# A change to a kernel

A Trainium2 kernel in raw Bass. Each change is traced through the code before it is run; then its result is given, and at the end why.

## The inputs

From the reference program:

~~~python
D_MODEL = 1024
BATCH = 1
SEQ = 256
DEPTH = 2
GRID_W = 64
CTX_LEN = 256
EPS = 1e-6
POOL_WIDTH = 512
POOL_WINDOWS = (2, 4, 8, 16)
POOL_GROUP = POOL_WIDTH // len(POOL_WINDOWS)
HY_WIDTH = 512
HY_EMB = 33
HY_BANDS = (HY_EMB - 1) // 2
HY_FILTER_HIDDEN = 64
MLA_HEADS = 8
QK_NOPE = 64
QK_ROPE = 32
QK_DIM = QK_NOPE + QK_ROPE
V_HEAD = 64
Q_LORA = 384
KV_LORA = 256
MLA_SCALE = QK_DIM ** -0.5
ROPE_BASE = 10000.0
Q_BLOCK = 128
D_FF = 4 * D_MODEL
N_BRANCH = 3
N_MOD = 6
OFF_POOL = 0
OFF_HY = OFF_POOL + POOL_WIDTH
OFF_Q = OFF_HY + 3 * HY_WIDTH
OFF_KV = OFF_Q + Q_LORA
OFF_GATE = OFF_KV + KV_LORA + QK_ROPE
D_IN = OFF_GATE + N_BRANCH * D_MODEL
kernel_name = 'hybrid_pool_hyena_mla_prefix_dit'
~~~

The reference program's inputs, by name, type and shape:

~~~text
x: float32 [1, 256, 1024]
c: float32 [1, 1024]
ctx: float32 [1, 256, 1024]
c_ctx: float32 [1024]
w_mod: float32 [2, 1024, 6144]
b_mod: float32 [2, 6144]
norm1_g: float32 [2, 1024]
norm2_g: float32 [2, 1024]
w_in: float32 [2, 1024, 5792]
pool_w: float32 [2, 4, 128, 128]
pool_scale: float32 [2, 512]
pool_out: float32 [2, 512, 1024]
hy_conv_w: float32 [2, 3, 1536]
hy_conv_b: float32 [2, 1536]
hy_f_w1: float32 [2, 33, 64]
hy_f_b1: float32 [2, 64]
hy_f_freq1: float32 [2, 64]
hy_f_w2: float32 [2, 64, 64]
hy_f_b2: float32 [2, 64]
hy_f_freq2: float32 [2, 64]
hy_f_w3: float32 [2, 64, 1024]
hy_decay: float32 [2, 2, 512]
hy_bias: float32 [2, 512]
hy_out: float32 [2, 512, 1024]
q_norm_g: float32 [2, 384]
w_uq: float32 [2, 384, 768]
kv_norm_g: float32 [2, 256]
w_ukv: float32 [2, 256, 1024]
w_o: float32 [2, 512, 1024]
w_out: float32 [2, 1024, 1024]
w_ff1: float32 [2, 1024, 4096]
w_ff2: float32 [2, 4096, 1024]
final_g: float32 [1024]
~~~

## The kernel

This version passes the check below. Parts that the changes do not touch are left out, as marked.

~~~python
import numpy as np
import concourse.bass as bass
from concourse import mybir
# ... lines 4 to 10 stand in the diff
T = SEQ + CTX
DEPTH = 2
EPS = 1e-6
POOL_WINDOWS = (2, 4, 8, 16)
# ... lines 15 to 19 left out
NOPE = 64
ROPE = 32
# ... lines 22 to 36 left out
SLOTS = 4
AHEAD = 3
MOD_FIRST = 2 * KB
PAIR_SLOTS = 4
WAVE = 4
WAVE_BANKS = (2, 3, 0, 1)
MOD_SLOTS = 2
MOD_COLS = D // 4
PAD = 8
NFREQ = 2 * SEQ // 2
SHIFT = 48
ROOM = 64
def _phases():
    out = []
    for layer in range(DEPTH):
        first = layer == 0
        def with_mods(pattern):
            return pattern if first else pattern.replace("m", "").replace("t", "")
        out += [(layer, *p) for p in [
            ("q", "MMM"), ("kv", "MM"), ("kpe", "M"),
            ("gate_c0", "MMMM"),
# ... lines 58 to 70 stand in the diff
BANKS_OF = {"wo": 2, "pool_out": 2, "hy_out": 2, "ff2a": 0.5, "ff2b": 0.5, "uq": 2, "ukv": 4, "pool_w": 4}
class Phase:
    def __init__(self, layer, name, pattern, g0, act0, dve0, part0):
        self.layer, self.name = layer, name
        self.g0, self.act0, self.dve0, self.part0 = g0, act0, dve0, part0
        self.per_unit = max(1, BANKS_OF.get(name, 1))
        self.mains = pattern.count("M")
        self.parts = (self.per_unit - 1) * self.mains
        self.results = int(self.mains * BANKS_OF.get(name, 1))
        self.after = [[] for _ in range(self.mains)]
# ... lines 81 to 87 stand in the diff
        j = -1
        for kind in pattern:
            if kind == "M":
# ... lines 91 to 113 stand in the diff
        if name in BY_ACT:
            act += p.results
        else:
            dve += p.results
# ... lines 118 to 126 stand in the diff
    for kind, i in order:
        if kind == "main":
            before = i - SLOTS - AHEAD
            key = at["main", before] + 0.25 if before >= 0 else -1.0 + i / 1000
# ... lines 131 to 137 stand in the diff
        keys.append((key, len(keys), kind, i))
    loads = [(kind, i) for _, _, kind, i in sorted(keys)]
    first = [("pair", 0), ("main", 0), ("main", 1), ("pair", 1), ("main", 2), ("main", 3), ("pair", 2), ("pair", 3),
             ("pair", 4), ("pair", 5), ("main", 4), ("pair", 6), ("pair", 7), ("main", 5)]
# ... lines 142 to 150 stand in the diff
LOADS = load_order(ORDER)
_COLS, _AT = {}, 0
for _name, _n in [("c", 2 * KB), ("gain", 4 * KB * 2), ("final_g", KB), ("pool_scale", DEPTH * 4),
                  ("conv_w", DEPTH * 3 * 3 * HYB), ("conv_b", DEPTH * 3 * HYB), ("hy_bias", DEPTH * HYB),
# ... lines 155 to 168 left out
def backbone(nc, x_in, units_in, pairs_in, mod_units_in, params_in, consts_in, fwd_in, inv_in, counts_in, emb_in, f_w12_in,
             f_w3_in, decay_in, filt_scratch, out):
    F, R = mybir.dt.float32, mybir.dt.float32r
    ALU, ACT, AX = mybir.AluOpType, mybir.ActivationFunctionType, mybir.AxisListType
    ctx = ExitStack()
    with ctx:
        def alloc(scope, name, shape, dt=F):
            return scope.enter_context(nc.sbuf_tensor(name, [128, *shape], dt))
        def by_layer(scope, name, blocks, shifts):
            room = alloc(scope, name, (blocks * T + ROOM,), R)
            return [room[:, at:at + blocks * T].rearrange("p (k t) -> p k t", t=T) for at in shifts]
        def sem(name):
# ... lines 181 to 186 stand in the diff
        raw = alloc(ctx, "raw", (SLOTS, 1024))
        wh = alloc(ctx, "wh", (SLOTS, 1024), R)
        wl = alloc(ctx, "wl", (SLOTS, 1024), R)
        sq_sum = alloc(ctx, "sq_sum", (T,))
        sq = alloc(ctx, "sq", (2, T))
        rstd = alloc(ctx, "rstd", (T,))
# ... lines 193 to 197 left out
        scales = alloc(ctx, "scales", (4, KB, 2))
# ... lines 199 to 203 left out
        def param(name, *shape):
            at, n = _COLS[name]
# ... lines 206 to 212 left out
        final_g = param("final_g")
        pool_scale = param("pool_scale", DEPTH, 4)
# ... lines 215 to 226 left out
        KBYTE = 256
# ... lines 228 to 257 left out
        with ExitStack() as s:
            alloc(s, "pad_n", (16 * KBYTE,))
            normed = alloc(s, "normed", (KB, T))
# ... lines 261 to 264 left out
        with ExitStack() as s:
# ... lines 266 to 268 left out
            fh_of = by_layer(s, "fh", 4, (0, SHIFT))
# ... lines 270 to 276 left out
        with ExitStack() as s:
# ... lines 278 to 280 left out
            padded = alloc(s, "padded", (4, 2, SEQ + 2 * PAD))
            sums = alloc(s, "sums", (2, 2, SEQ + 2 * PAD))
            uh = alloc(s, "uh", (4, T), R)
# ... lines 284 to 286 left out
        with ExitStack() as s:
# ... lines 288 to 298 left out
            mixh_of, mixl_of = ([v.rearrange("p a b -> p (a b)").rearrange("p (s c t) -> p s c t", s=2, t=SEQ) for v in at]
                                for at in (fh_of, fl_of))
            mix = sq[:, :, :].rearrange("p a b -> p (a b)").rearrange("p (c t) -> p c t", t=SEQ)
        with ExitStack() as s:
            hid_h_of = by_layer(s, "hid_h", 16, (0, SHIFT))
# ... lines 304 to 316 stand in the diff
        sine_in_s, f_w3_in_s, ftab_in_s = sem("sine_inputs_loaded"), sem("f_w3_loaded"), sem("ftab_loaded")
        decay_in_s = sems("decay_loaded")
        unit_loaded = sems("unit_loaded", SLOTS)
        hi_ready, lo_ready = sem("weight_hi_ready"), sem("weight_lo_ready")
        unit_done = sem("unit_multiplied")
        part_done = sem("part_multiplied")
        act_bank_free = sem("act_bank_free")
        dve_bank_free = sem("dve_bank_free")
        pair_loaded = sems("pair_loaded", PAIR_SLOTS)
        pair_done, pair_copied, pair_turned = sem("pair_multiplied"), sem("pair_rows_copied"), sem("pair_rows_turned")
        pair_added, pair_ready = sem("pair_added"), sem("pair_ready")
        x_squared, x_full = sem("x_squared"), sem("x_full_ready")
        x_paired_pool, x_paired_dve = sem("x_paired_by_gpsimd"), sem("x_paired_by_vector")
        mod_loaded = sems("mod_unit_loaded", MOD_SLOTS)
        gap_loaded = sem("gap_units_loaded")
        mod_done = sem("mod_unit_multiplied")
        mod_copied = sem("mod_rows_copied")
        mod_turned = sem("mod_rows_turned")
        mod_ready = sem("mod_ready")
# ... lines 336 to 339 left out
        normed_dve, normed_pool = sem("normed_by_vector"), sem("normed_by_gpsimd")
        x_hi, x_split = sem("x_hi_ready"), sem("x_split")
        dve_step = sem("dve_step")
        pool_step = sem("pool_step")
        act_step = sem("act_step")
        f_pre, f_arg_ready, f_sin = sem("f_pre"), sem("f_arg_ready"), sem("f_sin")
        f_env, f_parts, f_abs, f_summed = (sem(n) for n in ("f_env", "f_parts", "f_abs", "f_summed"))
        f_saved = [sems("f_saved_0", 5), sems("f_saved_1", 1) * 5]
        f_taps, f_weighted, f_l1, f_l1_ready = sem("f_taps"), sem("f_weighted"), sem("f_l1"), sem("f_l1_ready")
        f_spec, f_copied = sem("f_spec"), sem("f_copied")
        lat_sq_ready = sems("lat_sq_ready")
        lat_sumsq, lat_std, lat_rstd = sems("lat_sumsq"), sems("lat_std"), sems("lat_rstd")
        kpe_rotated, kpe_ready, kpe_spread = sem("kpe_rotated"), sem("kpe_ready"), sems("kpe_spread")
        q_ctx_ready = sem("q_ctx_ready")
        qpe_rotated, q_ready = sem("qpe_rotated"), sem("q_ready")
# ... lines 355 to 357 left out
        y_hi, y_split = sems("y_hi"), sems("y_split")
        counts_loaded, pool_mean, u_hi, u_split = (sems(n) for n in ("counts_loaded", "pool_mean", "u_hi", "u_split"))
        pads_clear, pool_hi = sems("pads_clear"), sems("pool_hi")
# ... lines 361 to 366 stand in the diff
            return [(0, slice(0, SEQ)), (1, slice(SEQ, T))] if layer == 0 else [(0, slice(0, SEQ))]
        def drained(layer, name, count=None):
            p = PHASES[layer, name]
            return 2 + (p.act0 if name in BY_ACT else p.dve0) + (p.results if count is None else count)
# ... lines 371 to 377 stand in the diff
            return 4 + v % 2
        def vectors_ready(engine, count):
            engine.wait_ge(mod_ready, count - MOD_FIRST // KB)
        def unit_width(g):
            return UNIT_WIDTHS.get(g, 1024)
        def wait_result(engine, p, j, i):
            if i == p.per_unit - 1:
                engine.wait_ge(unit_done, p.g0 + j + 1)
# ... lines 386 to 389 left out
        def gate_drained(layer, b, m):
            return drained(layer, f"gate_{b}0", m + 1)
        def by_stream(v):
            return v.rearrange("p (s t) -> p s t", t=SEQ)
        NORM_T = (T, T, T, SEQ, SEQ)
# ... lines 395 to 399 left out
        BY_POOL = (3, 7)
        def await_normed(engine, v, m):
            if v < 2 * DEPTH:
                engine.wait_ge(normed_dve, KB * v + m + 1)
            elif m in BY_POOL:
# ... lines 405 to 414 stand in the diff
            sp.dma_start(params[:, :], params_in).then_inc(params_in_s, 16)
            for c in range(4):
                sp.dma_start(h[:, 2 * c:2 * c + 2, :], x_in[:, 2 * c:2 * c + 2, :]).then_inc(h_in_s[c], 16)
            for kind, i in LOADS:
                if kind == "main":
                    if i >= SLOTS:
                        sp.wait_ge(lo_ready, i - SLOTS + 1)
                    n = unit_width(i)
                    sp.dma_start(raw[:, i % SLOTS, 0:n], units_in[i, :, 0:n]).then_inc(unit_loaded[i % SLOTS], 16)
                elif kind == "pair":
                    if i >= PAIR_SLOTS:
                        sp.wait_ge(pair_done, i - PAIR_SLOTS + 1)
                    sp.dma_start(pair_slots[i % PAIR_SLOTS], pairs_in[i]).then_inc(pair_loaded[i % PAIR_SLOTS], 16)
                else:
                    if i in GAP_SLOTS:
# ... lines 430 to 436 stand in the diff
                    else:
# ... lines 438 to 447 stand in the diff
            def chained(instruction):
                steps[0] += 1
                instruction.then_inc(pool_step, 1)
                pool.wait_ge(pool_step, steps[0])
# ... lines 452 to 457 left out
            for c in range(2):
                pool.wait_ge(x_squared, 2 * c + 2)
                pool.tensor_tensor(normed[:, 2 * c, :], normed[:, 2 * c, :], normed[:, 2 * c + 1, :], ALU.add).then_inc(x_paired_pool, 1)
            pool.wait_ge(pair_loaded[1], 16)
            pool.dma_start(ftab0[:, :, :], fwd_in).then_inc(ftab_in_s, 16)
            def squares(v, layer=None, name=None):
                n = NORM_T[v]
                for m in range(KB - 1):
                    pool.wait_ge(dve_bank_free, drained(layer, name, m + 1))
                    if m == 0:
                        pool.tensor_tensor(sq_sum[:, 0:n], h[:, 0, 0:n], h[:, 0, 0:n], ALU.mult).then_inc(squares_added, 1)
                        continue
                    pool.tensor_tensor(sq[:, m % 2, 0:n], h[:, m, 0:n], h[:, m, 0:n], ALU.mult).then_inc(h_squared, 1)
                    if m == KB - 2:
                        continue
                    pool.wait_ge(h_squared, squared_before(v) + m)
                    pool.wait_ge(squares_added, added_before(v) + m)
# ... lines 475 to 487 stand in the diff
                    pool.wait_ge(dve_bank_free, drained(layer, name, m + 1))
                    pool.tensor_tensor(y[:, m, 0:n], y[:, m, 0:n], gated[:, m % 2, 0:n], ALU.add).then_inc(y_added[layer], 1)
            def filter_parts(f):
# ... lines 491 to 515 left out
            for layer in range(DEPTH):
                n = width(layer)
                ns = n // SEQ
# ... lines 519 to 529 left out
                for g, w in enumerate(POOL_WINDOWS):
# ... lines 531 to 534 left out
                    for b in range(g + 1):
                        length -= step
                        dst = sums[:, b % 2, 0:ns, :]
# ... lines 538 to 540 left out
                    at = PAD - w // 2
# ... lines 542 to 565 left out
        def _(act):
            steps = [0]
            def chained(instruction):
                steps[0] += 1
                instruction.then_inc(act_step, 1)
                act.wait_ge(act_step, steps[0])
            def split(g):
                if g >= UNITS:
                    return
                if g >= SLOTS:
                    act.wait_ge(unit_done, g - SLOTS + 1)
                act.wait_ge(unit_loaded[g % SLOTS], 16 * (g // SLOTS + 1))
                n = unit_width(g)
                act.activation(wh[:, g % SLOTS, 0:n], raw[:, g % SLOTS, 0:n], ACT.Copy).then_inc(hi_ready, 1)
# ... lines 580 to 583 left out
            def copy_mod(v):
                act.wait_ge(mod_done, KB * (v + 1) - MOD_FIRST)
                if v > MOD_FIRST // KB:
                    act.wait_ge(mod_turned, v - MOD_FIRST // KB)
                act.activation(mod_rows[:, :], ps[:, mod_bank(v), 0:MOD_COLS], ACT.Copy).then_inc(mod_copied, 1)
            def hi_copy(dst, src, wait, value, signal):
                act.wait_ge(wait, value)
                act.activation(dst, src, ACT.Copy).then_inc(signal, 1)
            def std(v):
                n = NORM_T[v]
                if v:
# ... lines 595 to 602 stand in the diff
                if v == 0:
                    act.wait_ge(pair_ready, m + 1)
                for s in range(NORM_T[v] // SEQ):
                    t = slice(s * SEQ, (s + 1) * SEQ)
                    last = act.activation(normed[:, m, t], normed[:, m, t], ACT.Identity, bias=mods[:, shift, m, s:s + 1],
                                          scale=scales[:, v, m, s:s + 1])
                last.then_inc(x_full, 1)
            def norm_hi(v, m):
                act.wait_ge(x_full, KB * v + m + 1)
                n = NORM_T[v]
                act.activation(xh_of[v // 2][:, m, 0:n], normed[:, m, 0:n], ACT.Copy).then_inc(x_hi, 1)
# ... lines 614 to 629 left out
            def straight(layer, name):
                p = PHASES[layer, name]
                for j in range(p.mains):
                    split(p.g0 + j + AHEAD)
                    yield j, p
                    mod_events(p, j)
# ... lines 636 to 661 left out
            def lat_square(layer, i, bank, g, nt):
                act.wait_ge(unit_done, g + 1)
                act.activation(lat_sq[:, i, 0:nt], ps[:, bank, 0:nt], ACT.Square).then_inc(lat_sq_ready[layer], 1)
# ... lines 665 to 688 left out
            split(WAVE)
# ... lines 690 to 692 left out
            split(WAVE + 1)
            first_square_of(2)
            filter_copy(0, 2)
            first_square_of(3)
# ... lines 697 to 703 stand in the diff
            for i in range(5):
                filter_copy(1, i)
            for layer in range(DEPTH):
                n = width(layer)
                ns = n // SEQ
                if layer:
                    i = 0
                    for name, nt in (("q", n), ("kv", T)):
                        for j, p in straight(layer, name):
                            lat_square(layer, i, 2 + (p.dve0 + j) % 2, p.g0 + j, nt)
# ... lines 714 to 717 left out
                act.activation(rq[:, 0:n], ps[:, 4, 0:n], ACT.Sqrt, bias=eps[:, 0:1], scale=1.0 / QL).then_inc(lat_std[layer], 1)
                act.wait_ge(lat_sumsq[layer], 2)
                act.activation(rkv[:, :], ps[:, 5, :], ACT.Sqrt, bias=eps[:, 0:1], scale=1.0 / KVL).then_inc(lat_std[layer], 1)
                act.wait_ge(lat_sumsq[layer], 3)
                act.activation(small[:, 4:8], ps[:, 7, 0:4], ACT.Sqrt, bias=eps[:, 0:1], scale=1.0 / KVL).then_inc(lat_std[layer], 1)
# ... lines 723 to 741 left out
                for jb, (hd, s) in enumerate(jobs):
# ... lines 743 to 747 left out
                    for half in range(2 if jobs[jb][1] == 0 else 1):
                        act.activation(probs_t[jb % 3][:, 2 * half:2 * half + 2, :],
                                       ps[:, 6 + half, :].rearrange("p (k q) -> p k q", q=SEQ), ACT.Copy).then_inc(pt_act[layer], 1)
                for _ in straight(layer, "wo"):
                    pass
                for j, p in straight(layer, "pool"):
                    act.wait_ge(unit_done, p.g0 + j + 1)
                    act.wait_ge(pads_clear[layer], 2)
# ... lines 756 to 769 stand in the diff
                    pass
                for j, p in straight(layer, "hy"):
                    third, i = divmod(j, HYB)
                    act.wait_ge(unit_done, p.g0 + j + 1)
                    if third == 1 and i:
                        act.wait_ge(zv_ready[layer], i)
                    if third == 0 and i == 0:
                        act.wait_ge(dve_bank_free, drained(layer, "pool_w"))
                    dst = (z[:, i, 0:n], conv_v[:, 0:n], x0[:, i, 0:n])[third]
                    act.activation(dst, ps[:, 2 + (p.dve0 + j) % 2, 0:n], ACT.Identity, bias=conv_b[:, layer, j:j + 1],
                                   scale=conv_w[:, layer, 1, j:j + 1]).then_inc(conv_mid[layer], 1)
                for tb in range(2 * ns):
                    act.wait_ge(z_transposed[layer], tb + 1)
                    act.activation(z_t[:, tb, :], ps[:, 6 + tb % 2, :], ACT.Copy).then_inc(z_copied[layer], 1)
# ... lines 784 to 799 left out
                for half in "ab":
                    r0 = 16 * (2 * layer + (half == "b"))
                    def hidden_hi(i, r0=r0, n=n):
                        act.wait_ge(relu2_ready, r0 + i + 3)
                        act.activation(hid_h_of[layer][:, i, 0:n], relu2[:, i % 2, 0:n], ACT.Copy).then_inc(hid_hi, 1)
                    for j, p in straight(layer, "ff1" + half):
                        act.wait_ge(unit_done, p.g0 + j + 1)
                        act.wait_ge(relu2_ready, r0 + j + 1)
                        act.activation(relu[:, j % 2, 0:n], ps[:, (p.act0 + j) % 2, 0:n], ACT.Relu).then_inc(act_bank_free, 1)
# ... lines 809 to 816 stand in the diff
            steps = [0]
            def chained(instruction):
                steps[0] += 1
                instruction.then_inc(dve_step, 1)
                dve.wait_ge(dve_step, steps[0])
# ... lines 822 to 831 left out
            def add_mod(v):
                dve.wait_ge(mod_turned, v + 1 - MOD_FIRST // KB)
# ... lines 834 to 836 left out
            def loop(layer, name, drain=None):
                p = PHASES[layer, name]
                for j in range(p.mains):
                    split(p.g0 + j + AHEAD)
                    if drain is not None:
                        drain(p, j)
                    mod_events(p, j)
            def straight(layer, name):
                p = PHASES[layer, name]
                first_bank = 0 if name in BY_ACT else 2
                r0 = p.act0 if name in BY_ACT else p.dve0
                for j in range(p.mains):
                    split(p.g0 + j + AHEAD)
                    for i in range(p.per_unit):
                        wait_result(dve, p, j, i)
                        yield j, i, p, first_bank + (r0 + j * p.per_unit + i) % 2
                    mod_events(p, j)
            def norm_rstd(v):
                n = NORM_T[v]
                dve.wait_ge(std_ready, v + 1)
                dve.reciprocal(rstd[:, 0:n], rstd[:, 0:n]).then_inc(rstd_ready, 1)
                dve.wait_ge(rstd_ready, v + 1)
            def norm_by_rstd(v, m):
                n = NORM_T[v]
                dve.tensor_tensor(normed[:, m, 0:n], h[:, m, 0:n], rstd[:, 0:n], ALU.mult).then_inc(normed_dve, 1)
            def norm_lo(v, m):
                n = NORM_T[v]
                dve.wait_ge(x_hi, KB * v + m + 1)
                dve.tensor_tensor(xl_of[v // 2][:, m, 0:n], normed[:, m, 0:n], xh_of[v // 2][:, m, 0:n].bitcast(F), ALU.subtract).then_inc(x_split, 1)
            def norm(v):
                shift = VECTORS * (v // 2) + 3 * (v % 2)
                vectors_ready(dve, shift + 2)
                chained(dve.scalar_tensor_tensor(scales[:, v, :, :], mods[:, shift + 1, :, :], 1.0,
                                                 gains[:, v, :, :], ALU.add, ALU.mult))
                norm_rstd(v)
                lead = 2
# ... lines 873 to 878 stand in the diff
                v = 2 * DEPTH
# ... lines 880 to 888 stand in the diff
            def filter_sine_argument(stage):
                a, k = f_arg[:, :], f_turn[:, :]
                dve.wait_ge(f_pre, stage + 1)
                if stage:
                    dve.wait_ge(f_sin, stage)
                chained(dve.tensor_scalar(a, ps[:, 7, 0:SEQ], f_b[:, stage:stage + 1], f_freq[:, stage:stage + 1],
                                          ALU.add, ALU.mult))
                chained(dve.tensor_scalar(k, a, 1.0 / TWO_PI, ROUNDER, ALU.mult, ALU.add))
                chained(dve.tensor_scalar(k, k, ROUNDER, None, ALU.subtract))
# ... lines 898 to 951 left out
            for layer in range(DEPTH):
                n = width(layer)
                ns = n // SEQ
                latents = [(cqh, cql, q_g, j, n) for j in range(QB)] + [(ckh, ckl, kv_g, j, T) for j in range(KVB)]
                def latent(i, bank):
                    dh, dl, g, j, nt = latents[i]
                    dve.wait_ge(lat_sq_ready[layer], i + 1)
                    hi_lo(dh[:, j, 0:nt], dl[:, j, 0:nt], ps[:, bank, 0:nt], g[:, layer, j:j + 1])
                if layer == 0:
# ... lines 961 to 967 stand in the diff
                    dve.tensor_copy(k_pe_raw[0:ROPE, :], ps[0:ROPE, 2 + PHASES[0, "kpe"].dve0 % 2, :]).then_inc(dve_bank_free, 1)
                    filter_l1(1)
                else:
                    i = 0
                    for name in ("q", "kv"):
                        for _, _, _, bank in straight(layer, name):
                            latent(i, bank)
                            i += 1
                    for _, _, _, bank in straight(layer, "kpe"):
                        dve.tensor_copy(k_pe_raw[0:ROPE, :], ps[0:ROPE, bank, :]).then_inc(dve_bank_free, 1)
# ... lines 978 to 994 left out
                for j, i, _, bank in straight(layer, "uq"):
                    b = 2 * j + i
                    if b >= 2:
                        for half in range(2):
                            rows = slice(64 * half, 64 * half + 64)
                            last = dve.tensor_tensor(q_t[0:NOPE, 2 * (b - 2) + half, 0:n], ps[rows, bank, 0:n], rq[rows, 0:n], ALU.mult)
# ... lines 1001 to 1003 left out
                for j, i, _, bank in straight(layer, "ukv"):
                    if j == 0:
                        for half in range(2):
                            rows = slice(64 * half, 64 * half + 64)
                            last = dve.tensor_tensor(k_t[0:NOPE, 2 * i + half, :], ps[rows, bank, :], rkv[rows, :], ALU.mult)
                    else:
                        last = dve.tensor_scalar(v_t[:, i, :], ps[:, bank, :], small[:, 4 + i:5 + i], None, ALU.mult)
# ... lines 1011 to 1063 left out
                def branch_out(name, b):
                    first = {"c": 0, "a": 0, "b": KB}[b]
                    for j, i, p, bank in straight(layer, name):
                        m = 2 * j + i
                        dve.wait_ge(act_bank_free, gate_drained(layer, b, m))
                        if b != "c" and first + m >= 2:
                            dve.wait_ge(y_added[layer], first + m - 1)
                        dst = y[:, m, 0:n] if b == "c" else gated[:, m % 2, 0:n]
                        dve.tensor_tensor(dst, ps[:, bank, 0:n], sig[:, m, 0:n], ALU.mult).then_inc(dve_bank_free, 1)
# ... lines 1073 to 1076 left out
                        y_lo(KB - 1)
                def y_lo(m):
                    dve.wait_ge(y_hi[layer], m + 1)
                    dve.tensor_tensor(xl_of[layer][:, m, 0:n], y[:, m, 0:n], xh_of[layer][:, m, 0:n].bitcast(F), ALU.subtract).then_inc(y_split[layer], 1)
# ... lines 1081 to 1093 stand in the diff
                loop(layer, "gate_a2")
                branch_out("pool_out", "a")
                def hy_unit(third, i):
                    p = PHASES[layer, "hy"]
                    j = third * HYB + i
                    split(p.g0 + j + AHEAD)
                    dve.wait_ge(conv_mid[layer], j + 1)
                    dst = (z[:, i, 0:n], conv_v[:, 0:n], x0[:, i, 0:n])[third].rearrange("p (s t) -> p s t", t=SEQ)
                    src = ps[:, 2 + (p.dve0 + j) % 2, 0:n].rearrange("p (s t) -> p s t", t=SEQ)
                    chained(dve.scalar_tensor_tensor(dst[:, :, 1:SEQ], src[:, :, 0:SEQ - 1], conv_w[:, layer, 0, j:j + 1],
                                                     dst[:, :, 1:SEQ], ALU.mult, ALU.add))
                    dve.scalar_tensor_tensor(dst[:, :, 0:SEQ - 1], src[:, :, 1:SEQ], conv_w[:, layer, 2, j:j + 1],
                                             dst[:, :, 0:SEQ - 1], ALU.mult, ALU.add).then_inc(dve_bank_free, 1)
                    if third == 1:
                        dve.wait_ge(dve_bank_free, drained(layer, "hy", j + 1))
                        dve.tensor_tensor(z[:, i, 0:n], z[:, i, 0:n], conv_v[:, 0:n], ALU.mult).then_inc(zv_ready[layer], 1)
# ... lines 1110 to 1151 left out
                def residual(gate):
                    def drain(p, j, m):
                        bank = 2 + (p.dve0 + m) % 2
                        dve.wait_ge(unit_done, p.g0 + j + 1)
                        for s in range(ns):
                            t = slice(s * SEQ, (s + 1) * SEQ)
                            last = dve.scalar_tensor_tensor(h[:, m, t], ps[:, bank, t], mods[:, gate, m, s:s + 1],
# ... lines 1159 to 1197 left out
        def _(pe):
# ... lines 1199 to 1204 left out
            def blocks(dst, slot, mh, ml, n, k0=0, count=KB, first=True, last=True, at=0, ready=None):
                for k in range(count):
                    if ready:
                        pe.wait_ge(ready[0], ready[1] + k + 1)
                    if any(mh is v for v in mixh_of):
                        moving = mh[:, 0:n // SEQ, k, :], ml[:, 0:n // SEQ, k, :]
                    else:
                        moving = mh[:, k0 + k, 0:n], ml[:, k0 + k, 0:n]
                    mm = three(dst, *cols(slot, at + 128 * k), *moving, first and k == 0, last and k == count - 1)
                return mm
# ... lines 1215 to 1262 left out
            def loop(layer, name, main, j0=0):
                p = PHASES[layer, name]
                for j in range(j0, p.mains):
                    pe.wait_ge(lo_ready, p.g0 + j + 1)
                    main(p, j)
                    mod_events(p, j)
            def straight(layer, name):
                p = PHASES[layer, name]
                for j in range(p.mains):
                    pe.wait_ge(lo_ready, p.g0 + j + 1)
                    yield j, p, (p.g0 + j) % SLOTS
                    mod_events(p, j)
# ... lines 1275 to 1277 left out
            def dve_bank(p, i):
                pe.wait_ge(dve_bank_free, p.dve0 + i + 1)
                return 2 + (p.dve0 + i) % 2
# ... lines 1281 to 1288 left out
            def gates(layer, b):
                n = width(layer)
                def main(p, j):
# ... lines 1292 to 1303 left out
            def filter_spectrum(f, i):
                part, at = [(f_even[f], 0), (f_even[f], 128), (f_odd[f], 2 * NFREQ), (f_odd[f], NFREQ + 128),
# ... lines 1306 to 1343 left out
            first = [(g, WAVE_BANKS[g]) for g in range(WAVE)]
# ... lines 1345 to 1354 left out
                    filter_taps(m - 2)
            for i in (6, 7):
                filter_taps(i)
# ... lines 1358 to 1365 stand in the diff
                    for k in range(KB):
                        mm = three(ps[0:ROPE, bank, :], *cols(slot, k * ROPE, ROPE), xh_of[layer][:, k, :], xl_of[layer][:, k, :], k == 0, k == KB - 1)
                    mm.then_inc(unit_done, 1)
# ... lines 1369 to 1382 left out
            pe.wait_ge(dve_bank_free, drained(0, "kv"))
            for layer in range(DEPTH):
                n = width(layer)
                ns = n // SEQ
# ... lines 1387 to 1446 left out
                def transposes(jb):
# ... lines 1448 to 1451 left out
                    for kb in range(keys // 128):
                        for qb in range(2):
                            at = (kb % 2) * SEQ + qb * 128
# ... lines 1455 to 1469 left out
                def copies(jb):
# ... lines 1471 to 1488 left out
                def branch_out(name, ready, before):
                    mh, ml = (mixh_of[layer], mixl_of[layer]) if name == "hy_out" else (fh_of[layer], fl_of[layer])
                    for j, p, slot in straight(layer, name):
                        for i in range(2):
                            bank = dve_bank(p, 2 * j + i)
                            blocks(ps[:, bank, 0:n], slot, mh, ml, n, count=4, at=512 * i,
                                   ready=None if j + i else (ready, before)).then_inc((part_done, unit_done)[i], 1)
                branch_out("wo", o_ready[layer], HEADS // 2 * (ns - 1))
                for j, p, slot in straight(layer, "pool"):
                    bank = act_bank(p, j)
                    blocks(ps[:, bank, 0:n], slot, xh_of[layer], xl_of[layer], n).then_inc(unit_done, 1)
                gates(layer, "a0")
                gates(layer, "a1")
# ... lines 1502 to 1508 stand in the diff
                branch_out("pool_out", dve_bank_free, drained(layer, "pool_w", 0))
                def hy_main(p, j):
                    bank = dve_bank(p, j)
                    blocks(ps[:, bank, 0:n], (p.g0 + j) % SLOTS, xh_of[layer], xl_of[layer], n).then_inc(unit_done, 1)
                loop(layer, "hy", hy_main)
                pe.wait_ge(zv_ready[layer], HYB)
                for tb in range(2 * ns):
# ... lines 1516 to 1520 left out
                pe.wait_ge(z_copied[layer], 2 * ns)
                pe.wait_ge(tables_loaded[layer], 48)
                vectors_ready(pe, GROUPS - 1 if layer else MOD_FIRST // KB + 3)
                pe.wait_ge(dve_bank_free, drained(layer, "hy"))
# ... lines 1525 to 1557 left out
                for half in "ab":
# ... lines 1559 to 1567 left out
                    def down(p, j):
# ... lines 1569 to 1573 left out
                        blocks(ps[:, bank, 0:n], (p.g0 + j) % SLOTS, hid_h_of[layer], hid_l_of[layer], n, k0=8 * (j % 2),
                               first=j % 2 == 0, last=j % 2 == 1, ready=(hid_ready, before) if j < 2 else None).then_inc(unit_done, 1)
# ... lines 1576 to 1579 left out
def _units(w):
# ... lines 1581 to 1584 left out
    def padded(a):
        return np.concatenate([a, np.zeros((*a.shape[:2], 1024 - a.shape[2]), a.dtype)], axis=2) if a.shape[2] < 1024 else a
    out = []
    for (layer, name), p in PHASES.items():
# ... lines 1589 to 1611 left out
        elif name in ("wo", "pool_out", "hy_out"):
# ... lines 1613 to 1632 left out
def _pairs(w):
    first = w["w_mod"][0, :, :2 * D].reshape(KB, 128, 2, KB, 128)
    return first.transpose(3, 1, 0, 2, 4).reshape(KB, 128, KB, 256)
def _params(w):
    def blocks(v):
        v = np.asarray(v)
        return v.reshape(-1, v.shape[-1] // 128, 128).transpose(2, 0, 1).reshape(128, -1)
# ... lines 1640 to 1657 left out
    for name, (at, n) in _COLS.items():
        out[:, at:at + n] = cols[name]
    return out
def _tables():
# ... lines 1662 to 1668 left out
    half = ROPE // 2
# ... lines 1670 to 1681 left out
    turn = 2 * np.pi * (t * k % n) / n
# ... lines 1683 to 1693 left out
    at = np.arange(SEQ)
# ... lines 1695 to 1732 left out
~~~

## The check

Each version is built for the chip and then run in the instruction-level simulator with its race detector on. The run must end, and the outputs must be finite and agree with the reference within bounds. A version can fail by a data race, a semaphore race, a deadlock, NaN or inf, wrong values, a read of memory that it has not written, or a refusal by the build. The simulator fills memory that was never written with NaN and refuses most reads of bytes that still belong to an earlier tile.

## Change 1, to the kernel above

~~~diff
--- before.py
+++ after.py
@@ -4,7 +4,7 @@
 from contextlib import ExitStack
 D = 1024
 KB = D // 128
-GATE_PARTS = {"c0": 0, "c1": 4, "a0": 0, "a1": 2, "a2": 4, "b0": 0, "b1": 3, "b2": 6}
+GATE_PARTS = {"c0": 0, "c1": 4, "a0": 0, "a1": 2, "a2": 5, "b0": 0, "b1": 3, "b2": 6}
 B_PARTS = ("b0", "b1", "b2")
 SEQ = 256
 CTX = 256
@@ -58,13 +58,13 @@
             ("uq", "MMM"), ("ukv", "MM"), ("gate_c1", "MMMM"),
             ("wo", with_mods("MMmmMMmm")),
             ("pool", with_mods("MMmmMMmm")),
-            ("gate_a0", with_mods("MMmm")), ("gate_a1", with_mods("MMmm")), ("pool_w", "M"),
-            ("gate_a2", with_mods("MMmmMMmm")), ("pool_out", "MMMM"),
+            ("gate_a0", with_mods("MMmm")), ("gate_a1", with_mods("MMmmM")), ("pool_w", "M"),
+            ("gate_a2", with_mods("MMmmMmm")), ("pool_out", "MMMM"),
             ("hy", with_mods("MMmmMMmmMMmmMMmmMMMM")), ("gate_b0", "MMM"), ("gate_b1", "MMM"), ("gate_b2", "MM"),
             ("hy_out", "MMMM"),
-            ("w_out", "MMMMMMMM" + ("mmmm" + 7 * "t" if first else "mmm" + 5 * "t")),
-            ("ff1a", with_mods("MMMMMMmmMMMmmMMMmmMMmmMM")), ("ff2a", with_mods("MMMMmmMMMmmMMMmmMMmmMMmmMM")),
-            ("ff1b", with_mods("MMMMmmMMMmmMMMmmMMmmMMmmMM")), ("ff2b", with_mods("MM" * 8 + "mmmm" + 5 * "t")),
+            ("w_out", "MMMMMMMM" + (16 if first else 8) * "t"),
+            ("ff1a", with_mods("MMMMMMMMmmMMmmMMmmMMmm")), ("ff2a", with_mods("MMmmMMMmmMMMmmMMMmmMMmmMMm")),
+            ("ff1b", 16 * "M"), ("ff2b", 16 * "M" + with_mods(13 * "t")),
         ]]
     return out
 BY_ACT = (*("gate_" + b for b in GATE_PARTS), "pool", "ff1a", "ff1b")
@@ -81,7 +81,7 @@
         self.tail = []
 def plan():
     out, g, act, dve, part = {}, 0, 0, 0, 0
-    mod, copy, copied, turn, order = MOD_FIRST, None, False, None, []
+    mod, copies, turn, lead, order = MOD_FIRST, [], None, 0, []
     for layer, name, pattern in _phases():
         p = Phase(layer, name, pattern, g, act, dve, part)
         out[layer, name] = p
@@ -91,23 +91,23 @@
                 j += 1
                 order.append(("main", p.g0 + j))
                 if turn is not None:
-                    p.after[j].append(("turn", turn))
-                    turn = None
-                if copy is not None:
-                    if copied:
-                        turn, copy, copied = copy, None, False
+                    if lead:
+                        lead -= 1
                     else:
-                        p.after[j].append(("copy", copy))
-                        copied = True
+                        p.after[j].append(("turn", turn))
+                        turn = None
+                if turn is None and copies:
+                    turn, lead = copies.pop(0), 1
+                    p.after[j].append(("copy", turn))
             else:
                 (p.tail if kind == "t" else p.after[j]).append(("unit", mod))
                 order.append(("unit", mod))
                 if mod % KB == KB - 1:
                     if kind == "t":
-                        copy = mod // KB
+                        copies.append(mod // KB)
                     else:
                         p.after[j].append(("copy", mod // KB))
-                        turn = mod // KB
+                        turn, lead = mod // KB, 0
                 mod += 1
         g += p.mains
         part += p.parts
@@ -118,9 +118,7 @@
     assert mod == KB * GROUPS and turn is None
     return out, g, order
 def gap_units(layer, name, count):
-    p = PHASES[layer, name]
-    units = [i for what, i in p.after[-1] + p.tail if what == "unit"]
-    return units[-count:]
+    return [i for _, i in PHASES[layer, name].tail][-count:]
 def load_order(order):
     at = {what: place for place, what in enumerate(order)}
     keys = []
@@ -131,7 +129,8 @@
         else:
             if i in GAP_SLOTS:
                 layer, name, slot = GAP_SLOTS[i]
-                key = at["main", PHASES[layer, GAP_FREE[name]].g0 + slot] + 0.3
+                key = at["main", PHASES[layer, GAP_FREE[name]].g0 + slot % 10] + 0.3 if name == "ff2b" or slot < 10 else \
+                    at["main", PHASES[layer, name].g0 + slot - 10] + 0.3
             else:
                 r = RING.index(i)
                 key = at["unit", RING[r - MOD_SLOTS]] if r >= MOD_SLOTS else at["main", 4 * WAVE]
@@ -142,9 +141,10 @@
     return first + [load for load in loads if load not in first]
 PHASES, UNITS, ORDER = plan()
 GAP_FREE = {"w_out": "hy_out", "ff2b": "ff2b"}
-GAP_SLOTS = {i: (layer, name, slot) for layer, name, count in ((0, "w_out", 9), (0, "ff2b", 7), (1, "w_out", 8))
+GAP_SLOTS = {i: (layer, name, slot) for layer, name, count in ((0, "w_out", 14), (0, "ff2b", 11), (1, "w_out", 6))
              for slot, i in enumerate(gap_units(layer, name, count))}
-GAP_COUNTS = {(0, "w_out"): 9, (0, "ff2b"): 16, (1, "w_out"): 24}
+GAP_COUNTS = {(0, "w_out"): 14, (0, "ff2b"): 25, (1, "w_out"): 31}
+GAP_XL_LAST = max(i for i, (_, name, slot) in GAP_SLOTS.items() if name == "ff2b" and slot < 4)
 RING = [i for kind, i in ORDER if kind == "unit" and i not in GAP_SLOTS]
 UNIT_WIDTHS = {PHASES[layer, name].g0 + j: n for layer in range(DEPTH) for name, n in (("kpe", KB * ROPE), ("uq", 2 * QL), ("pool_w", 512))
                for j in range(PHASES[layer, name].mains)}
@@ -181,6 +181,9 @@
             return ctx.enter_context(nc.semaphore(name))
         def sems(name, n=DEPTH):
             return [sem(f"{name}_{i}") for i in range(n)]
+        with ExitStack() as s:
+            alloc(s, "pad_x", (2 * KB * T + ROOM,))
+            gap_xl = alloc(s, "gap_xl", (4, 1024))
         h = alloc(ctx, "h", (KB, T))
         xh_of = by_layer(ctx, "xh", KB, (0, SHIFT))
         xl_of = by_layer(ctx, "xl", KB, (0, SHIFT))
@@ -304,13 +307,23 @@
             hid_l_of = by_layer(s, "hid_l", 16, (0, SHIFT))
             relu = alloc(s, "relu", (2, T))
             relu2 = alloc(s, "relu2", (2, T))
+            gained = alloc(s, "gained", (KB, SEQ))
         with ExitStack() as s:
             alloc(s, "pad_g", (48 * KBYTE + 2 * ROOM,))
-            gap_w_out = alloc(s, "gap_w_out", (9, 1024))
+            gap_hy = alloc(s, "gap_hy", (9, 1024))
+            alloc(s, "pad_i", (5 * KBYTE,))
+            gap_top = alloc(s, "gap_top", (1024,))
+        with ExitStack() as s:
+            gap_sig = alloc(s, "gap_sig", (4, 1024))
         with ExitStack() as s:
             alloc(s, "pad_h", (64 * KBYTE + 2 * ROOM,))
-            gap_ff2b = alloc(s, "gap_ff2b", (7, 1024))
+            gap_relu = alloc(s, "gap_relu", (7, 1024))
+        gap_slots = {"w_out": [gap_hy[:, a, :] for a in range(9)] + [gap_top[:, :]] + [gap_sig[:, a, :] for a in range(4)],
+                     "ff2b": [gap_xl[:, a, :] for a in range(4)] + [gap_relu[:, a, :] for a in range(7)]}
         S_BANKS = (4, 5, 2, 3)
+        KV1_BANK = 4
+        def pooled_bank(p, g):
+            return 2 + (p.dve0 + g) % 2 if g < 2 else 4 + g
         neg_max, row_sum = small[:, 8:12], small[:, 12:16]
         ps = ctx.enter_context(nc.psum_tensor("ps", [128, 8, 512], F))
         params_in_s, consts_in_s, h_in_s = sem("params_loaded"), sem("consts_loaded"), sems("h_loaded", 4)
@@ -361,6 +374,7 @@
         tables_loaded, conv_mid, zv_ready, z_transposed, z_copied = (sems(n) for n in ("tables_loaded", "conv_mid", "zv_ready", "z_transposed", "z_copied"))
         z_spec, z_cross, spec_ready, conv_done, hy_mixed, hy_hi, hy_ready = (sems(n) for n in ("z_spec", "z_cross", "spec_ready", "conv_done", "hy_mixed", "hy_hi", "hy_ready"))
         spec_tmp_ready = sems("spec_tmp_ready")
+        gain_ready = sem("final_gain_ready")
         relu2_ready, hid_hi, hid_ready = sem("relu2_ready"), sem("hid_hi"), sem("hid_ready")
         out_stored = sem("out_stored")
         def streams(layer):
@@ -371,7 +385,7 @@
         def mod_slot(i):
             if i in GAP_SLOTS:
                 layer, name, slot = GAP_SLOTS[i]
-                return {"w_out": gap_w_out, "ff2b": gap_ff2b}[name][:, slot, :], gap_loaded, 16 * GAP_COUNTS[layer, name]
+                return gap_slots[name][slot], gap_loaded, 16 * GAP_COUNTS[layer, name]
             r = RING.index(i)
             return mod_ring[:, r % MOD_SLOTS, :], mod_loaded[r % MOD_SLOTS], 16 * (r // MOD_SLOTS + 1)
         def mod_bank(v):
@@ -405,10 +419,6 @@
                 engine.wait_ge(normed_pool, BY_POOL.index(m) + 1)
             else:
                 engine.wait_ge(normed_dve, KB * v + m + 1 - sum(b < m for b in BY_POOL))
-        def norm_scale(v, m, s):
-            return scales[:, v, m, s:s + 1] if v < 2 * DEPTH else final_g[:, m:m + 1]
-        def normed_at(v, m, t):
-            return (normed if v < 2 * DEPTH else h)[:, m, t]
         block = ctx.enter_context(nc.Block())
         @block.sync
         def _(sp):
@@ -430,7 +440,11 @@
                         layer, name, slot = GAP_SLOTS[i]
                         if slot == 0 and name == "w_out":
                             sp.wait_ge(hy_mixed[layer], HYB * (DEPTH - layer))
-                        elif slot == 0:
+                        elif name == "w_out" and slot == 10:
+                            sp.wait_ge(dve_bank_free, drained(layer, "hy_out"))
+                        elif name == "ff2b" and slot == 0:
+                            sp.wait_ge(unit_done, PHASES[layer, "ff2b"].g0)
+                        elif slot == 4:
                             sp.wait_ge(hid_ready, 2 + 16 * (2 * layer + 2))
                     elif RING.index(i) >= MOD_SLOTS:
                         sp.wait_ge(mod_done, RING[RING.index(i) - MOD_SLOTS] - MOD_FIRST + 1)
@@ -438,10 +452,12 @@
                         sp.wait_ge(f_spec, 5 * DEPTH)
                     buffer, loaded, _ = mod_slot(i)
                     sp.dma_start(buffer, mod_units_in[i - MOD_FIRST]).then_inc(loaded, 16)
-            for m in BY_POOL[-1], KB - 2:
-                await_normed(sp, 2 * DEPTH, m)
-            sp.dma_start(out, h[:, :, 0:SEQ]).then_inc(out_stored, 16)
-            sp.wait_ge(out_stored, 16)
+            pieces = (slice(0, 4), slice(4, 6), slice(6, 8))
+            for piece in pieces:
+                for m in range(piece.start, piece.stop):
+                    await_normed(sp, 2 * DEPTH, m)
+                sp.dma_start(out[:, piece, :], gained[:, piece, :]).then_inc(out_stored, 16)
+            sp.wait_ge(out_stored, 16 * len(pieces))
         @block.gpsimd
         def _(pool):
             steps = [0]
@@ -475,13 +491,9 @@
                     pool.tensor_tensor(sq_sum[:, 0:n], sq_sum[:, 0:n], sq[:, m % 2, 0:n], ALU.add).then_inc(squares_added, 1)
             def apply_rstd(v):
                 pool.wait_ge(rstd_ready, v + 1)
-                n = NORM_T[v]
                 for m in BY_POOL:
-                    chained(pool.tensor_tensor(normed_at(v, m, slice(0, n)), h[:, m, 0:n], rstd[:, 0:n], ALU.mult))
-                    for s in range(n // SEQ):
-                        dst = normed_at(v, m, slice(s * SEQ, (s + 1) * SEQ))
-                        last = pool.tensor_scalar(dst, dst, norm_scale(v, m, s), None, ALU.mult)
-                    last.then_inc(normed_pool, 1)
+                    pool.wait_ge(gain_ready, m + 1)
+                    pool.tensor_tensor(gained[:, m, :], gained[:, m, :], rstd[:, 0:SEQ], ALU.mult).then_inc(normed_pool, 1)
             def add_branch(layer, name):
                 n = width(layer)
                 for m in range(KB):
@@ -595,8 +607,13 @@
                     act.wait_ge(dve_bank_free, drained((v - 1) // 2, "w_out" if v % 2 else "ff2b"))
                     act.wait_ge(squares_added, added_before(v + 1))
                     act.activation(sq[:, 1, 0:n], h[:, KB - 1, 0:n], ACT.Square).then_inc(last_squared, 1)
+                if v == 2 * DEPTH:
+                    final_gain(KB - 1)
                 act.wait_ge(sumsq_ready, v + 1)
                 act.activation(rstd[:, 0:n], ps[:, SUMSQ_BANK[v], 0:n], ACT.Sqrt, bias=eps[:, 0:1], scale=1.0 / D).then_inc(std_ready, 1)
+            def final_gain(m):
+                act.wait_ge(dve_bank_free, drained(DEPTH - 1, "ff2b", m + 1))
+                act.activation(gained[:, m, :], h[:, m, 0:SEQ], ACT.Copy, scale=final_g[:, m:m + 1]).then_inc(gain_ready, 1)
             def norm_full(v, m):
                 shift = VECTORS * (v // 2) + 3 * (v % 2)
                 await_normed(act, v, m)
@@ -697,7 +714,7 @@
             split(WAVE + 2)
             filter_copy(0, 3)
             split(WAVE + 3)
-            lat_square(0, 4, 2 + (PHASES[0, "kv"].dve0 + 1) % 2, 4, T)
+            lat_square(0, 4, KV1_BANK, 4, T)
             filter_copy(0, 4)
             filter_absolutes(1)
             split(2 * WAVE)
@@ -756,14 +773,17 @@
                     act.activation(padded[:, j, 0:ns, PAD:PAD + SEQ],
                                    ps[:, (p.act0 + j) % 2, 0:n].rearrange("p (s t) -> p s t", t=SEQ),
                                    ACT.Copy).then_inc(act_bank_free, 1)
+                def pooled_hi(g):
+                    hi_copy(by_stream(uh[:, g, 0:n]), padded[:, g, 0:ns, PAD:PAD + SEQ], pool_mean[layer], g + 1, u_hi[layer])
                 gates(layer, "a0")
-                for g in range(4):
-                    hi_copy(by_stream(uh[:, g, 0:n]), padded[:, g, 0:ns, PAD:PAD + SEQ], pool_mean[layer], g + 1, u_hi[layer])
+                for g in range(3):
+                    pooled_hi(g)
                 gates(layer, "a1")
+                pooled_hi(3)
                 for j, p in straight(layer, "pool_w"):
                     for g in range(4):
                         wait_result(act, p, j, g)
-                        act.activation(fh_of[layer][:, g, 0:n], ps[:, 2 + (p.dve0 + g) % 2, 0:n], ACT.Copy, scale=pool_scale[:, layer, g:g + 1])\
+                        act.activation(fh_of[layer][:, g, 0:n], ps[:, pooled_bank(p, g), 0:n], ACT.Copy, scale=pool_scale[:, layer, g:g + 1])\
                            .then_inc(pool_hi[layer], 1)
                 gates(layer, "a2")
                 for _ in straight(layer, "pool_out"):
@@ -809,8 +829,9 @@
                         if j:
                             hidden_hi(j - 1)
                     hidden_hi(15)
-                    for _ in straight(layer, "ff2" + half):
-                        pass
+                    for j, _ in straight(layer, "ff2" + half):
+                        if (layer, half) == (DEPTH - 1, "b") and j % 2 and j > 1:
+                            final_gain(j // 2 - 1)
                 (norm if layer == 0 else std)(2 * layer + 2)
         @block.vector
         def _(dve):
@@ -873,6 +894,8 @@
                 for m in range(KB + lead):
                     if m < KB:
                         norm_by_rstd(v, m)
+                    if v == 2 and m == lead:
+                        dve.wait_ge(mod_done, GAP_XL_LAST - MOD_FIRST + 1)
                     if m >= lead:
                         norm_lo(v, m - lead)
             def final_norm():
@@ -880,9 +903,8 @@
                 norm_rstd(v)
                 for m in range(KB):
                     if m not in BY_POOL:
-                        t = slice(0, SEQ)
-                        dve.scalar_tensor_tensor(normed_at(v, m, t), h[:, m, t], norm_scale(v, m, 0), rstd[:, t],
-                                                 ALU.mult, ALU.mult).then_inc(normed_dve, 1)
+                        dve.wait_ge(gain_ready, m + 1)
+                        dve.tensor_tensor(gained[:, m, :], gained[:, m, :], rstd[:, 0:SEQ], ALU.mult).then_inc(normed_dve, 1)
             def hi_lo(dst_h, dst_l, src, scale):
                 chained(dve.tensor_scalar(dst_h, src, scale, None, ALU.mult))
                 dve.scalar_tensor_tensor(dst_l, src, scale, dst_h.bitcast(F), ALU.mult, ALU.subtract).then_inc(dve_bank_free, 1)
@@ -961,7 +983,7 @@
                     for i in range(WAVE):
                         latent(i, WAVE_BANKS[i])
                         split(WAVE + i)
-                    latent(WAVE, 2 + (PHASES[0, "kv"].dve0 + 1) % 2)
+                    latent(WAVE, KV1_BANK)
                     filter_l1(0)
                     split(2 * WAVE)
                     dve.wait_ge(unit_done, PHASES[0, "kpe"].g0 + 1)
@@ -1081,13 +1103,17 @@
                 branch_out("wo", "c")
                 for _ in straight(layer, "pool"):
                     pass
-                loop(layer, "gate_a0")
-                for g in range(4):
+                def pooled_lo(g):
                     dve.wait_ge(u_hi[layer], g + 1)
                     dve.tensor_tensor(by_stream(ul[:, g, 0:n]), padded[:, g, 0:ns, PAD:PAD + SEQ],
                                       by_stream(uh[:, g, 0:n].bitcast(F)), ALU.subtract).then_inc(u_split[layer], 1)
+                loop(layer, "gate_a0")
+                for g in range(3):
+                    pooled_lo(g)
                 loop(layer, "gate_a1")
-                for _, g, _, bank in straight(layer, "pool_w"):
+                pooled_lo(3)
+                for _, g, p, _ in straight(layer, "pool_w"):
+                    bank = pooled_bank(p, g)
                     dve.wait_ge(pool_hi[layer], g + 1)
                     dve.scalar_tensor_tensor(fl_of[layer][:, g, 0:n], ps[:, bank, 0:n], pool_scale[:, layer, g:g + 1],
                                              fh_of[layer][:, g, 0:n].bitcast(F), ALU.mult, ALU.subtract).then_inc(dve_bank_free, 1)
@@ -1358,8 +1384,8 @@
             def first_kv():
                 p = PHASES[0, "kv"]
                 pe.wait_ge(lo_ready, p.g0 + 2)
-                bank = dve_bank(p, 1)
-                blocks(ps[:, bank, :], (p.g0 + 1) % SLOTS, xh_of[0], xl_of[0], T).then_inc(unit_done, 1)
+                pe.wait_ge(pair_added, KB)
+                blocks(ps[:, KV1_BANK, :], (p.g0 + 1) % SLOTS, xh_of[0], xl_of[0], T).then_inc(unit_done, 1)
             def key_pe(layer):
                 for j, p, slot in straight(layer, "kpe"):
                     bank = dve_bank(p, j)
@@ -1502,7 +1528,9 @@
                 for j, p, slot in straight(layer, "pool_w"):
                     for g in range(4):
                         pe.wait_ge(u_split[layer], g + 1)
-                        bank = dve_bank(p, g)
+                        if g < 2:
+                            dve_bank(p, g)
+                        bank = pooled_bank(p, g)
                         three(ps[:, bank, 0:n], *cols(slot, 128 * g), uh[:, g, 0:n], ul[:, g, 0:n], True, True)\
                             .then_inc(unit_done if g == 3 else part_done, 1)
                 gates(layer, "a2")
~~~

### Trace

1. The hunks, in the diff's order.
   - `GATE_PARTS`: `a2` moves from 4 to 5, following one more main in `gate_a1`.
   - `_phases`: mod units `m`/`t` are redistributed. `w_out` gets 16 or 8 tail units, `ff1b` none, `ff2b` 13 tail units in layer 0.
   - `plan`: `copies` list and `lead` counter replace `copy`/`copied`.
   - `gap_units` and load keys: only tail units, and `slot % 10`.
   - `GAP_SLOTS` counts become 14, 11, 6; `GAP_COUNTS` 14, 25, 31; `GAP_XL_LAST` is new.
   - Buffers: `gap_xl`, `gained`, `gap_hy`, `gap_top`, `gap_sig`, `gap_relu`, all overlays; `KV1_BANK = 4`; `pooled_bank`.
   - `gain_ready` semaphore; `mod_slot` uses `gap_slots`.
   - SP: new wait chain for gap loads; output stored in three pieces.
   - GpSimd, ScalarE, VectorE: the final norm goes through `gained`; pooled group 3 is moved after `gate_a1`; VectorE waits on `mod_done` before `norm_lo` when `v == 2`.
   - PE: `first_kv` uses bank 4 after `pair_added`; `pool_w` uses banks 6 and 7 for g = 2, 3.

2. Mod unit total. Before, layer 0 has wo 4, pool 4, a0 2, a1 2, a2 4, hy 8 = 24, then w_out 11, ff1a 8, ff2a 10, ff1b 10, ff2b 9 = 72, and layer 1 w_out 8, so 80 in all. After: 24 + 16 + 8 + 11 + 0 + 13 = 72, plus 8, again 80. The `assert mod == KB * GROUPS` is met as before.

3. Gates. `gate_a0` 2 mains, `gate_a1` 3, `gate_a2` 3: parts 0–1, 2–4, 5–7. `"a2": 5` agrees, and the total is 8.

4. Gap counts. Tails are 16, 13 and 8 units; gaps take 14, 11 and 6. Cumulative sums 14, 25, 31 equal `GAP_COUNTS`. Can an `ff2b` load raise `gap_loaded` early, while the PE waits for 16 * 14? Its slot 0 waits `unit_done >= ff2b.g0`, which lies behind all of `w_out`, so no later load fills that count.

5. The SP wait chain, run by hand for layer 0 `w_out`, slots 0 to 13:
   - slot 0: `if slot == 0 and name == "w_out"` → `hy_mixed[0] >= HYB * 2`.
   - slots 1–3: no branch is taken, so they issue after slot 0 in SP order.
   - slot 4: the first test fails (slot is not 0), `name == "w_out" and slot == 10` fails, `name == "ff2b" and slot == 0` fails, and then `elif slot == 4:` is true. It has no name test. SP executes `sp.wait_ge(hid_ready, 2 + 16 * (2 * layer + 2))`, with layer 0: `hid_ready >= 34`.

   The old branch was `elif slot == 0:` after the `w_out` test, so it reached only `ff2b`. The new one also takes `w_out`, which has slot 4 in both layers (14 and 6 units).

6. Question: could `hid_ready` already be 34 at that point? The increments are on left-out lines. The printed uses fix its scale: each half has `r0 = 16 * (2 * layer + (half == "b"))`, the hidden blocks number 16 per half (`hidden_hi(0)` to `hidden_hi(15)`), and PE `down` takes `ready=(hid_ready, before)`. The same value 34 guarded the layer 0 `ff2b` overlay on the relu buffers, meaning both halves of layer 0 are finished. Offset 2 leaves 2 before `ff1a`, 18 after it, 34 only after `ff1b`. Before `ff1a` has run it cannot be 34.

7. Can `ff1a` and `ff1b` run while SP stands there? SP is one instruction stream walking `LOADS` in order. Slot 4's key is `at["main", PHASES[0, "hy_out"].g0 + 4] + 0.3`; `hy_out` is `"MMMM"`, so g0 + 4 is `w_out.g0`. A main load has key `at["main", i - SLOTS - AHEAD] + 0.25`, with `SLOTS + AHEAD = 7`. Main `w_out.g0 + 7` has key `at["main", w_out.g0] + 0.25` and goes out just before the blocked load; `w_out.g0 + 8`, which is `ff1a.g0`, has a larger key and is behind it.

   So no `ff1a` weights enter `raw`. ScalarE `split` for that unit waits on `unit_loaded`, `lo_ready` does not rise, and PE's `pe.wait_ge(lo_ready, p.g0 + j + 1)` in `ff1a` is never met. `hid_ready` then never reaches 34.

8. A second side of the same cycle: the PE's multiplications for the `w_out` tail need `gap_loaded >= 16 * 14` through `mod_slot`, and only slots 0–3 were issued, 64 of 224. The line that places the tail on the PE is left out, but step 7 closes the cycle without it.

9. Might another load order put slot 4 after `ff1b`? `load_order` sorts by key, and the fixed `first` list holds only early pairs and mains. Nothing moves the slot 4 load later, and `ORDER` has `w_out` mains well before `ff1b`.

10. Remaining places, briefly.
    - `KV1_BANK` 4: PE adds `pe.wait_ge(pair_added, KB)`, while ScalarE `lat_square` and VectorE `latent(WAVE, KV1_BANK)` read the same bank. The other users of bank 4 at that time are partly left out.
    - `pooled_bank`: g = 2, 3 give banks 6, 7. The last earlier readers shown are `ACT.Copy` of `ps[:, 6 + half, :]` in the attention loop, which the last `o_ready` and `wo` follow. `p.dve0 + g` stays counted through `dve_bank_free`, so `dve_bank` numbering holds for later phases.
    - `pooled_hi(3)` and `pooled_lo(3)` both precede `pool_w`, and PE waits `u_split >= 4` at g = 3, so the order is closed.
    - Final gain: `final_gain` runs for j = 3, 5, …, 15, giving m = 0 to 6, and `std` adds m = 7. VectorE and GpSimd wait `gain_ready >= m + 1`. The total of 8 is complete.
    - Output pieces: SP waits `await_normed` for m = 0..7, then `out_stored >= 48` for three DMAs. This matches the Trainium skill's DMA page, where all 16 per DMA means landed.
    - `gap_xl`: VectorE's `mod_done` wait keeps `norm_lo` from overwriting `gap_xl` before its units are multiplied.

11. Weighing. The overlays and bank moves carry possible risks partly hidden by left-out lines, but the untested name in `elif slot == 4:` makes SP wait during layer 0 `w_out` for a count that only `ff1b` of that layer can supply, with the weights of `ff1a` queued behind that very wait. This holds on every schedule. The forecast is that the run stops with SP, ScalarE, VectorE and PE waiting on each other.

Verdict before the run: it deadlocks (chance of passing: 4 in 100).

### Result

The version deadlocked.

~~~text
DeadlockException: Deadlock detected!
simulate(): machine quiescent with 52 timeline(s) still parked — deadlock:
  core 0 I-1805: parked on SemWait { wait: SyncWait { sync_type: semaphore, id: 111, ant_name: Some("unit_loaded_0"), wait_mode: sem_ge_imm, wait_value: Some(304), wait_reg: None }, receive_overhead_ns: 8 }
  core 0 I-267: parked on SemWait { wait: SyncWait { sync_type: semaphore, id: 254, ant_name: Some("hid_ready"), wait_mode: sem_ge_imm, wait_value: Some(34), wait_reg: None }, receive_overhead_ns: 0 }
  core 0 I-3902: parked on SemWait { wait: SyncWait { sync_type: semaphore, id: 115, ant_name: Some("weight_hi_ready"), wait_mode: sem_ge_imm, wait_value: Some(73), wait_reg: None }, receive_overhead_ns: 7 }
[cut]
~~~

## Trying a fix

Steps 5 to 7 found this fault. I-267 is SP's wait for `hid_ready` 34, from `elif slot == 4:`. `unit_loaded_0` at 304 (16 * 19) and `weight_hi_ready` at 73 both concern unit 72, `ff1a.g0`. Layer 1 `w_out` has the same slip, with 66.

~~~diff
--- before.py
+++ after.py
@@ -445,5 +445,5 @@
                         elif name == "ff2b" and slot == 0:
                             sp.wait_ge(unit_done, PHASES[layer, "ff2b"].g0)
-                        elif slot == 4:
+                        elif name == "ff2b" and slot == 4:
                             sp.wait_ge(hid_ready, 2 + 16 * (2 * layer + 2))
                     elif RING.index(i) >= MOD_SLOTS:
~~~

Slots 4 to 9 of `w_out` then follow the `hy_mixed` wait, and unit 72 can load; the `ff2b` relu overlay keeps its wait. Slot 10 of `ff2b` sorts beside slot 0, ahead of that wait, but its bytes begin 6144 floats after `relu`, past `relu2` and `gained`. The risk is a hidden race on `gap_top`, `gap_sig` or bank 4, whose other users are partly left out. No count changes, so passing is likely. Chance of passing: 86 in 100.

The patched version deadlocked.

~~~text
DeadlockException: Deadlock detected!
simulate(): machine quiescent with 27 timeline(s) still parked — deadlock:
  core 0 I-1975: parked on SemWait { wait: SyncWait { sync_type: semaphore, id: 252, ant_name: Some("relu2_ready"), wait_mode: sem_ge_imm, wait_value: Some(18), wait_reg: None }, receive_overhead_ns: 8 }
  core 0 I-1977: parked on DeviceAcquire { device: Engine { engine: Activation, component: WAIT_STAGE }, role: OTHER, parts: DeviceParts { mask: 65535, mode: 0 } }
  core 0 I-340: parked on SemWait { wait: SyncWait { sync_type: semaphore, id: 116, ant_name: Some("weight_lo_ready"), wait_mode: sem_ge_imm, wait_value: Some(90), wait_reg: None }, receive_overhead_ns: 0 }
  core 0 I-4047: parked on SemWait { wait: SyncWait { sync_type: semaphore, id: 253, ant_name: Some("hid_hi"), wait_mode: sem_ge_imm, wait_value: Some(14), wait_reg: None }, receive_overhead_ns: 7 }
[cut]
~~~

### A second try, on top of the first

The first fault is gone: SP no longer parks on `hid_ready`, and a second slip of the change shows. `ff1a` reads `MMMMMMMMmmMMmmMMmmMMmm`, which is 8 + 6 = 14 mains, where 16 stood before; `ff2a` has 2 + 3 + 3 + 3 + 2 + 2 = 15 instead of 16. ScalarE ends its loop with `hidden_hi(12)`, 13 copies, then calls `hidden_hi(15)`, which waits for `relu2_ready` 18; 14 blocks on top of the offset 2 give 16. `hid_hi` at 14, likely VectorE's wait for block 13, stays at 13. VectorE has split up to unit 72 + 13 + 3 = 88, so SP's `weight_lo_ready` 90 is not met. The message is cut after these. Both patterns need 16 mains in both layers. Appending the missing `M`s keeps every mod unit's place among the mains before it, and both patterns end in a main as before.

~~~diff
--- before.py
+++ after.py
@@ -64,5 +64,5 @@
             ("hy_out", "MMMM"),
             ("w_out", "MMMMMMMM" + (16 if first else 8) * "t"),
-            ("ff1a", with_mods("MMMMMMMMmmMMmmMMmmMMmm")), ("ff2a", with_mods("MMmmMMMmmMMMmmMMMmmMMmmMMm")),
+            ("ff1a", with_mods("MMMMMMMMmmMMmmMMmmMMmmMM")), ("ff2a", with_mods("MMmmMMMmmMMMmmMMMmmMMmmMMmM")),
             ("ff1b", 16 * "M"), ("ff2b", 16 * "M" + with_mods(13 * "t")),
         ]]
~~~

All four feed-forward phases then have 16 mains, so `hidden_hi(15)` finds its block and `hid_ready` can reach 34. The mod units stay 8 and 11, so the total of 80 and the gap counts hold. The vector finished in `ff1a` is copied at main 13 and turned at main 14. The remaining risk is a race or a wrong value in code that neither run reached: the `ff2b` gap buffers, `gained`, and the layer 1 phases. Chance of passing: 81 in 100.

The patched version passed the check.

The pass bears out both slips together; the second run, with the name test alone, had shown the short patterns hanging by themselves. The missing main of `ff2a` was never tested alone. The patched version was not run on a chip. The patch cures both faults without a new wait and gives up no part of the change. "SP no longer parks on `hid_ready`" is read from SP having gone on to the wait for `weight_lo_ready` 90.

## Why change 1 failed

Two rules in the code decide the case. A wait placed before a load that its own count depends on can never be met. Before the change, `elif slot == 0:` followed the `w_out` test, so `w_out` could not reach the wait for `hid_ready`.

A phase must have as many mains as the fixed counts around it assume: `hidden_hi(15)` and the steps of 16 in `r0` need 16 mains in `ff1a`, and the old patterns had them.

A chip would hang as well: the Trainium skill's page on hangs lists an unsatisfiable set of semaphore waits as a cause.

The trace in hindsight. The forecast was right. Step 5 decided it (`elif slot == 4:` "has no name test"), and step 7 placed `ff1a.g0` behind the blocked load.

A count in step 6 is false for this version. Step 2 counted mod units (80 before and after, correct) but not mains, so the shortened `ff1a` and `ff2a` were missed. Step 6 took 16 hidden blocks per half from `hidden_hi(15)` without testing the `ff1a` pattern, which supplied 14; with its own offset of 2, its 18 after `ff1a` would have been 16, and its 34 after `ff1b` would have been 32. Step 11 repeats the slip where it says that `ff1b` of that layer can supply the count: even with its weights loaded, layer 0 would not have reached 34. The first try missed this too, and its forecast paid with a second deadlock.

Step 6's offset of 2 in `hid_ready` rests on left-out increments, and the second run's printed lines, which name `relu2_ready` and `hid_hi`, do not test it; step 8 leans on a left-out PE line. The overlay and bank 4 doubts of steps 10 and 11 were not settled by the deadlocks; the patched version keeps those lines and passed the check.

To carry over. When a branch keyed on a slot number is added to a shared load loop, run it for every phase that has that slot, and check that the loads feeding its count are not queued behind it. When a schedule string is rewritten, recount its mains as well as its inserted units.
